# A change to a kernel

A Trainium2 kernel in Tile. Each change is traced through the code before it is run; then its result is given, and at the end why.

## The inputs

From the reference program:

~~~python
D_MODEL = 2048
BATCH = 1
SEQ = 256
DEPTH = 1
HEAD_DIM = 128
N_HEADS = D_MODEL // HEAD_DIM
N_HEADS_SB = N_HEADS // 2
N_HEADS_DIL = N_HEADS - N_HEADS_SB
D_SB = N_HEADS_SB * HEAD_DIM
D_DIL = N_HEADS_DIL * HEAD_DIM
QKV_WIDTH = 3 * (D_SB + D_DIL)
DILATED_BRANCHES = ((128, 1), (512, 4), (2048, 16))
QUERY_BLOCK = 128
D_FF = 5504
CONV_WIDTH = 3
ROPE_THETA = 10000.0
RMS_EPS = 1e-6
DEPTH_2 = 2
CHUNK = 64
Q_BLOCK = 128
MLA_HEADS = 8
QK_NOPE = 128
QK_ROPE = 64
V_HEAD = 128
Q_LORA = 512
KV_LORA = 256
MLA_WIDTH = MLA_HEADS * V_HEAD
CONV_WIDTH_2 = D_MODEL - MLA_WIDTH
CONV_GROUPS = 8
CONV_K = 31
D_FF_2 = 4 * D_MODEL
LN_EPS = 1e-5
ALPHA = (2.0 * DEPTH_2) ** 0.25
BETA = (8.0 * DEPTH_2) ** -0.25
IN_COLS = Q_LORA + KV_LORA + QK_ROPE + 2 * CONV_WIDTH_2
_drawn_inputs = setup_inputs
def setup_inputs(seed=0):
    out = dict(first_inputs(seed))
    for name, value in second_inputs(seed + 1).items():
        if name != "x":
            out[name + "_2"] = value
    return out
def setup_inputs(seed=0):
    import zlib
    import numpy as np
    out = dict(_drawn_inputs(seed))
    spreads = {}
    factors = {'conv_b': 3.392,
     'ln_in_g_2': 2.852,
     'ln_in_b_2': 2.731,
     'g_q_2': 8.0,
     'w_uq_2': 2.73,
     'g_kv_2': 8.0,
     'b_glu_2': 8.0,
     'b_dw_2': 6.101,
     'g_cln_2': 8.0,
     'b_cln_2': 8.0}
    for name, (base, spread) in spreads.items():
        noise = np.random.default_rng([zlib.crc32(name.encode()), seed]).standard_normal(out[name].shape)
        drawn = base * np.exp(spread * noise) if base else spread * noise
        out[name] = __import__('jax').numpy.asarray(drawn.astype(out[name].dtype))
    for name, factor in factors.items():
        out[name] = (out[name] * factor).astype(out[name].dtype)
    return out
~~~

## The kernel

This version passes the check below. Parts that the changes do not touch are left out, as marked.

~~~python
from contextlib import ExitStack
import numpy as np
import concourse.bass as bass
import concourse.tile as tile
from concourse import mybir
from concourse._compat import with_exitstack
F32 = mybir.dt.float32
F32R = mybir.dt.float32r
I32 = mybir.dt.int32
AF = mybir.ActivationFunctionType
ALU = mybir.AluOpType
AX = mybir.AxisListType
PSUM = bass.MemoryType.PSUM
P = 128
S = 256
D = 2048
DFF = 5504
DFF2 = 8192
RMS_EPS = 1e-6
LN_EPS = 1e-5
ALPHA = 4.0 ** 0.25
SC1 = 128 ** -0.5
SC2 = 192 ** -0.5
ROUND = 12582912.0
# ... lines 25 to 27 left out
VECS = [
# ... lines 29 to 33 left out
NV = sum(n for _, n in VECS)
NVB = -(-NV // P)
# ... lines 36 to 39 left out
    ones = np.ones((P, P))
    tri = k > q
    sbm = k < q
    def causal2(f):
        m = f(np.arange(S)[:, None], np.arange(S)[None, :])
        return np.concatenate([m[:P, :P], m[P:, :]], axis=1)
    def count(qq, kk):
        dist = qq - kk
        c = (dist <= 128).astype(np.int64) + (dist % 4 == 0) + (dist % 16 == 0)
        return np.where(dist >= 0, c, 0)
    cnt = causal2(count)
    mla = causal2(lambda qq, kk: (kk // 64) <= (qq // 64))
    inv1 = (10000.0 ** (-np.arange(0, 128, 2) / 128)).astype(np.float32)
    ang = (np.arange(S, dtype=np.float32)[:, None] * inv1[None, :]).astype(np.float64)
    cos = np.concatenate([np.cos(ang), np.cos(ang)], axis=1).reshape(2, P, 128).transpose(1, 0, 2).reshape(P, 256)
    sin = np.concatenate([-np.sin(ang), np.sin(ang)], axis=1).reshape(2, P, 128).transpose(1, 0, 2).reshape(P, 256)
    inv2 = np.broadcast_to(10000.0 ** (-np.arange(0, 64, 2) / 64), (P, 32))
    keep = [ident, ones, ones / 1024.0, np.where(mla, 0.0, -1e30), inv2]
    early = [tri, sbm, cnt, np.where(cnt > 0, 0.0, -1e30), cos, sin]
    return (np.concatenate([a.astype(np.float32) for a in keep], axis=1),
            np.concatenate([a.astype(np.float32) for a in early], axis=1))
@with_exitstack
def block_then_hybrid_kernel(ctx, tc, ins, keep, early, out, stop=99, log=None):
    nc = tc.nc
    x = ins["x"]
    cp = ctx.enter_context(tc.tile_pool(name="cp", bufs=1))
    raw_p = ctx.enter_context(tc.tile_pool(name="raw", bufs=3))
    hi_p = ctx.enter_context(tc.tile_pool(name="hi", bufs=3))
    lo_p = ctx.enter_context(tc.tile_pool(name="lo", bufs=3))
    y_p = ctx.enter_context(tc.tile_pool(name="y", bufs=12))
    w_p = ctx.enter_context(tc.tile_pool(name="w", bufs=6))
    st_p = ctx.enter_context(tc.tile_pool(name="st", bufs=24))
    acc_p = ctx.enter_context(tc.tile_pool(name="acc", bufs=5, space=PSUM))
    ms_p = ctx.enter_context(tc.tile_pool(name="ms", bufs=2, space=PSUM))
    hp_p = ctx.enter_context(tc.tile_pool(name="hp", bufs=1, space=PSUM))
    ctx.enter_context(tc.manual_schedule())
    def ytile(shape, dt, name):
        return y_p.tile(shape, dt, tag="y", name=name)
    def wtile(name="w", n=512):
        return w_p.tile([P, n], F32, tag="w", name=name)
    def stat(n=8):
        return st_p.tile([P, n], F32, tag="st", name="st")
    def bank(name="acc"):
        return acc_p.tile([P, 512], F32, tag="acc", name=name)
    def misc(name="ms"):
        return ms_p.tile([P, 512], F32, tag="ms", name=name)
    def mm(o, l, r, start, stop):
        nc.tensor.matmul(o, l, r, start=start, stop=stop)
    act = nc.scalar.activation
    stt = nc.vector.scalar_tensor_tensor
    xr = cp.tile([P, 2, D], F32, name="xr")
    kc = cp.tile([P, keep.shape[1]], F32, name="kc")
    vec = cp.tile([P, NVB * P], F32, name="vec")
    mhalf = cp.tile([P, 8], F32, name="mhalf")
    rope2 = cp.tile([P, 2, 2, 64], F32, name="rope2")
    ident = kc[:, 0:128]
    ones_row = kc[0:1, 128:256]
    mean_w = kc[:, 256:384]
    mla_m = kc[:, 384:768]
    inv2 = kc[:, 768:800]
    halfpi = cp.tile([P, 1], F32, name="halfpi")
    g0 = ytile([P, D], F32, "nat")
    nc.scalar.dma_start(out=kc[:, 0:2 * P], in_=keep[:, 0:2 * P])
    nc.scalar.dma_start(out=g0[0:1, :], in_=ins["pre_mix_gain"])
    def first_loads():
        nc.sync.dma_start(out=xr[:, 0, :], in_=x[0, 0:P, :])
        load(0)
        nc.sync.dma_start(out=xr[:, 1, :], in_=x[0, P:S, :])
        for t in range(1, LOAD):
            load(t)
        nc.sync.dma_start(out=kc[:, 2 * P:], in_=keep[:, 2 * P:])
    def spread_gain():
        for c in range(4):
            ps = misc("gps")
            mm(ps, ones_row, g0[0:1, c * 512:(c + 1) * 512], True, True)
            nc.vector.tensor_copy(gn0[:, c * 512:(c + 1) * 512], ps)
    ec = ytile([P, early.shape[1]], F32, "ec")
    ones = kc[:, 128:256]
    tri, sbm = ec[:, 0:128], ec[:, 128:256]
    dcnt, dneg = ec[:, 256:640], ec[:, 640:1024]
    cos1 = ec[:, 1024:1280].rearrange("p (t c) -> p t c", t=2)
    sin1 = ec[:, 1280:1536].rearrange("p (t c) -> p t c", t=2)
    gn0 = ytile([P, D], F32, "nat")
    vbase = {}
    stage = ytile([P, NVB, P], F32, "stage")
    r0 = 0
    vdmas = []
    for name, n in VECS:
        vbase[name] = r0
        src = ins[name]
        nd = len(src.shape)
        flat = {1: "(r p) -> r p", 2: "a (r p) -> (a r) p", 3: "a b (r p) -> (a b r) p"}[nd]
        src = src.rearrange(flat, p=P)
        done = 0
        while done < n:
            b, r = divmod(r0 + done, P)
            m = min(n - done, P - r)
            vdmas.append((stage[r:r + m, b, :], src[done:done + m, :]))
            done += m
        r0 += n
    pos_i = cp.tile([P, 2], I32, name="pos_i")
    nc.vector.memset(mhalf, -0.5)
    nc.vector.memset(halfpi, float(np.pi / 2))
    def vcol(name, i):
        c = vbase[name] + i
        return vec[:, c:c + 1]
    def load_vec(b):
        n = min(P, NV - b * P)
        ps = misc("vps")
        nc.tensor.transpose(ps[:, 0:n], stage[0:n, b, :], ident[0:n, 0:n])
        nc.vector.tensor_copy(vec[:, b * P:b * P + n], ps[:, 0:n])
    def vec_gen():
        nc.gpsimd.dma_start(out=ec, in_=early)
        for o, i in vdmas:
            nc.gpsimd.dma_start(out=o, in_=i)
        nc.gpsimd.dma_start(out=pos_i, in_=ins["positions_2"].rearrange("o (t p) -> p (o t)", p=P))
        for _ in range(12):
            yield
        for b in range(NVB):
            load_vec(b)
            yield
    def rope_tables():
        posf = stat()
        nc.vector.tensor_copy(posf[:, 0:2], pos_i)
        w = wtile("rt")
        ang, kk, r = (w[:, j * 64:(j + 1) * 64] for j in range(3))
        for t in range(2):
            nc.vector.tensor_scalar(ang[:, t * 32:(t + 1) * 32], inv2, posf[:, t:t + 1], None, ALU.mult)
        yield
        nc.vector.tensor_scalar(kk, ang, float(1 / (2 * np.pi)), ROUND, ALU.mult, ALU.add)
        nc.vector.tensor_scalar(kk, kk, ROUND, None, ALU.subtract)
        stt(r, kk, -C1, ang, ALU.mult, ALU.add)
        stt(r, kk, -C2, r, ALU.mult, ALU.add)
        stt(r, kk, -C3, r, ALU.mult, ALU.add)
        nc.vector.tensor_scalar(r, r, 3.1415925, -3.1415925, ALU.min, ALU.max)
        yield
        r3 = r.rearrange("p (t c) -> p t c", t=2)
        act(rope2[:, 1, :, 32:64], r3, AF.Sin)
        act(rope2[:, 1, :, 0:32], r3, AF.Sin, scale=-1.0)
        act(ang, r, AF.Abs)
        a3 = ang.rearrange("p (t c) -> p t c", t=2)
        act(rope2[:, 0, :, 0:32], a3, AF.Sin, scale=-1.0, bias=halfpi)
        yield
        nc.vector.tensor_copy(rope2[:, 0, :, 32:64], rope2[:, 0, :, 0:32])
        yield
    lanes = [[], [], [], [], [], [], []]
    def step_lane(n):
        ln = lanes[n]
        while ln:
            try:
                next(ln[0])
                break
            except StopIteration:
                ln.pop(0)
    owed = [0.0]
    def advance(slot, share=1.0):
        step_lane(slot)
        owed[0] = min(owed[0] + PACE[any(lanes[0:4])] * share, 2.0)
        while owed[0] >= 1.0:
            owed[0] -= 1.0
            step_lane(5)
        if slot % 2:
            step_lane(4)
            step_lane(6)
    def pause(n):
        for _ in range(n):
            yield
    def drain(*which):
        while any(lanes[w] for w in which):
            for w in which:
                step_lane(w)
    items = []
    class Item:
        bound = None
        def __init__(self, src, nk, cols, mms, begin=None, post=None, pool_lo=False):
            self.src, self.nk, self.cols, self.mms = src, nk, cols, mms
            self.begin, self.post, self.pool_lo = begin, post, pool_lo
        def load(self):
            n = self.nk * self.cols
            self.raw = raw_p.tile([P, 2048], F32, tag="raw", name="raw")
            v = self.raw[:, 0:n].rearrange("p (k c) -> p k c", k=self.nk)
            for (a, b), s in self.src:
                nc.sync.dma_start(out=v[:, :, a:b], in_=s.rearrange("(k p) c -> p k c", p=P))
        def split(self, parts):
            n = self.nk * self.cols
            if self.pool_lo:
                parts = 2
            hi = hi_p.tile([P, 2048], F32R, tag="hi", name="hi")
            lo = lo_p.tile([P, 2048], F32R, tag="lo", name="lo")
            eng = nc.gpsimd if self.pool_lo else nc.vector
            if parts == 1 or self.pool_lo:
                nc.scalar.copy(hi[:, 0:n], self.raw[:, 0:n])
            for j in range(parts):
                q = slice(j * n // parts, (j + 1) * n // parts)
                if parts > 1 and not self.pool_lo:
                    nc.scalar.copy(hi[:, q], self.raw[:, q])
                eng.tensor_sub(lo[:, q], self.raw[:, q], hi[:, q].bitcast(F32))
            self.hi = hi[:, 0:n].rearrange("p (k c) -> p k c", k=self.nk)
            self.lo = lo[:, 0:n].rearrange("p (k c) -> p k c", k=self.nk)
            self.raw = None
    LOAD, SPLIT, PACE = 5, 2, (1.0, 0.8)
    def load(t):
        if t < len(items):
            items[t].load()
    def split(t, parts=1):
        if t < len(items):
            items[t].split(parts)
    def products(t, part=None, mid=None):
        it = items[t]
        if part != 1 and it.begin:
            it.begin()
        fs = it.mms(it.hi, it.lo, part)
        for j, f in enumerate(fs):
            f()
            if part is None:
                advance(j * 4 // len(fs), it.nk * it.cols / 2048)
            if mid and j == (len(fs) - 1) // 2:
                mid()
        if part != 0:
            it.hi = it.lo = None
    def after(t):
        if items[t].post:
            items[t].post()
    def head(e, b, first=False):
        b.norm(1, 0)
        b.turn(0, 0)
        b.ready(1)
        b.turn(1, 0)
        products(e + 1, 0)
        if first:
            b.norm(0, 1)
            b.turn(0, 1)
            split(e + 2, 2)
            products(e + 1, 1)
            b.norm(1, 1)
            b.turn(1, 1)
            split(e + 3)
            load(e + 6)
            products(e + 2, 0)
        else:
            split(e + 3)
            load(e + 6)
            def mid():
                b.norm(0, 1)
                b.turn(0, 1)
            products(e + 2, 0, mid)
            b.norm(1, 1)
            def mid():
                b.turn(1, 1)
            products(e + 1, 1, mid)
        b.norm(2, 0)
        b.norm(2, 1)
        def mid():
            b.turn(2, 0)
            b.turn(2, 1)
        products(e + 2, 1, mid)
        split(e + 4)
        load(e + 7)
        b.norm(3, 0)
        b.norm(3, 1)
        split(e + 5)
        load(e + 8)
        def mid():
            b.turn(3, 0)
            b.turn(3, 1)
        products(e + 3, None, mid)
        split(e + 6)
        load(e + 9)
        products(e + 4)
        b.finish()
        after(e + 4)
    def stream(first):
        first_loads()
        spread_gain()
        first.ready(0)
        first.norm(0, 0)
        split(0, 2)
        head(-1, first, True)
        t, n = 4, len(items)
        while t < n:
            if log:
                log(t, items[t])
            load(t + LOAD)
            split(t + SPLIT)
            if t + 1 < n and items[t + 1].bound:
                e = t + 1
                b = items[e].bound
                products(t, 0)
                products(e, 0)
                items[e].post(0)
                b.ready(0)
                if e + 1 < n:
                    b.norm(0, 0)
                products(t, 1)
                products(e, 1)
                split(e + 2)
                load(e + 5)
                items[e].post(1)
                if e + 1 == n:
                    b.ready(1)
                    return
                head(e, b)
                t = e + 5
                continue
            products(t)
            after(t)
            t += 1
    def a_items(srcs, nm, aT, post, begin=None, pool_lo=False):
        st = {}
        res = []
        last = len(srcs) - 1
        for g, (src, nk) in enumerate(srcs):
            def mms(hi, lo, part, g=g, nk=nk):
                if g == 0 and part != 1:
                    st["b"] = []
                fs = []
                for m in range(nm):
                    def f(m=m):
                        if g == 0 and part != 1:
                            st["b"].append(bank())
                        b = st["b"][m]
                        a = aT(g)
                        t = slice(0, S) if part is None else slice(part * P, (part + 1) * P)
                        o = b.rearrange("p (h t) -> p h t", h=2)[:, :, t]
                        for i in range(nk):
                            c = slice(m * P, (m + 1) * P)
                            first, end = g == 0 and i == 0 and part != 1, g == last and i == nk - 1 and part != 0
                            mm(o, hi[:, i, c], a[:, i, :, t], first, False)
                            mm(o[:, 0], lo[:, i, c], a[:, i, 0, t], False, end)
                    fs.append(f)
                return fs
            res.append(Item(src, nk, nm * P, mms,
                            begin=begin if g == 0 else None,
                            post=(lambda: post(st.pop("b"))) if g == last else None, pool_lo=pool_lo))
        return res
    def b_items(srcs, cols, aT, post, begin=None, pool_lo=False, bound=None):
        st = {}
        res = []
        last = len(srcs) - 1
        for g, (src, nk) in enumerate(srcs):
            def mms(hi, lo, part, g=g, nk=nk):
                fs = []
                for tb, half in [(tb, h) for tb in (range(2) if part is None else (part,)) for h in range(2)]:
                    def f(tb=tb, half=half):
                        if g == 0 and half == 0:
                            st[tb] = bank()
                        b = st[tb][:, 0:cols]
                        a = aT(g)
                        t = slice(tb * P, (tb + 1) * P)
                        n2 = (nk + 1) // 2
                        for i in range(n2) if half == 0 else range(n2, nk):
                            first, end = g == 0 and i == 0, g == last and i == nk - 1
                            mm(b, a[:, i, 0, t], hi[:, i, :], first, False)
                            mm(b, a[:, i, 0, t], lo[:, i, :], False, False)
                            mm(b, a[:, i, 1, t], hi[:, i, :], False, end)
                    fs.append(f)
                return fs
            def done(tb=None):
                for k in range(2) if tb is None else (tb,):
                    post(k, st.pop(k))
            res.append(Item(src, nk, cols, mms, begin=begin if g == 0 else None,
                            post=done if g == last else None, pool_lo=pool_lo))
        res[-1].bound = bound
        return res
    def rows(w, c0, c1, k0, k1, step=4):
        return [([((0, c1 - c0), w[k * P:min(k + step, k1) * P, c0:c1])], min(step, k1 - k))
                for k in range(k0, k1, step)]
    def power(ms, n):
        r = stat()
        nc.gpsimd.tensor_tensor(r[:, 0:n], ms, mhalf[:, 0:n], ALU.pow)
        return r
    def rms_rstd(ss, n, width):
        t = stat()
        nc.vector.tensor_scalar(t[:, 0:n], ss, 1.0 / width, RMS_EPS, ALU.mult, ALU.add)
        return power(t[:, 0:n], n)
    def new_T(name, n):
        return [ytile([P, 4, 2, S], F32R, name) for _ in range(n)]
    def nat_vec(ap):
        t = ytile([P, D], F32, "nat")
        nc.sync.dma_start(out=t, in_=ap.partition_broadcast(P))
        return t
    def ln_stats(bn):
        mv = stat()
        nc.vector.bn_aggr(mv[:, 0:2], bn)
        t = stat()
        nc.vector.tensor_scalar(t[:, 0:1], mv[:, 1:2], LN_EPS, None, ALU.add)
        r = power(t[:, 0:1], 1)
        nc.vector.tensor_scalar(r[:, 1:2], mv[:, 0:1], r[:, 0:1], -1.0, ALU.mult, ALU.mult)
        return mv, r
    def bn_tile():
        return st_p.tile([P, 24], F32, tag="bn", name="bn")
    class Bound:
        def __init__(self, stats, gain, bias=None, cols=None):
            self.stats, self.gain, self.bias, self.cols = stats, gain, bias, cols
            self.s, self.n = {}, {}
        def ready(self, tb):
            if tb == 0:
                self.g = self.gain()
                self.b = self.bias() if self.bias else None
                hT["t"] = new_T("hT", 4)
            self.s[tb] = self.stats(tb)
        def late(self, c):
            return c >= 2 and self.cols is not None
        def norm(self, c, tb):
            cs = slice(c * 512, (c + 1) * 512)
            xc = xr[:, tb, cs]
            if self.bias:
                mv, r = self.s[tb]
                if self.late(c):
                    act(xc, xc, AF.Identity, scale=r[:, 0:1], bias=r[:, 1:2])
                else:
                    stt(xc, xc, mv[:, 0:1], self.g[:, cs], ALU.subtract, ALU.mult)
                    stt(xc, xc, r[:, 0:1], self.b[:, cs], ALU.mult, ALU.add)
                self.n[c, tb] = xc
            else:
                n = self.n[c, tb] = wtile("xn")
                if self.late(c):
                    act(n, xc, AF.Copy, scale=self.s[tb][:, 0:1])
                else:
                    stt(n, xc, self.s[tb][:, 0:1], self.g[:, cs], ALU.mult, ALU.mult)
        def turn(self, c, tb):
            src, dst = self.n.pop((c, tb)), hT["t"][c]
            t = slice(tb * P, (tb + 1) * P)
            ps = misc("tps")
            for i in range(4):
                nc.tensor.transpose(ps[:, i * P:(i + 1) * P], src[:, i * P:(i + 1) * P], ident)
            if self.late(c):
                hf = wtile("hf")
                for i in range(4):
                    g, b = self.cols(4 * c + i)
                    act(hf[:, i * P:(i + 1) * P], ps[:, i * P:(i + 1) * P], AF.Identity, scale=g, bias=b)
                h3 = hf.rearrange("p (k t) -> p k t", k=4)
                nc.vector.tensor_copy(dst[:, :, 0, t], h3)
            else:
                h3 = ps.rearrange("p (k t) -> p k t", k=4)
                nc.scalar.copy(dst[:, :, 0, t], h3)
            nc.vector.tensor_sub(dst[:, :, 1, t], h3, dst[:, :, 0, t].bitcast(F32))
        def finish(self):
            if not (self.bias and self.cols):
                return
            def gen():
                for c in (2, 3):
                    for tb in range(2):
                        xc, cs = xr[:, tb, c * 512:(c + 1) * 512], slice(c * 512, (c + 1) * 512)
                        yield
                        nc.vector.tensor_mul(xc, xc, self.g[:, cs])
                        yield
                        nc.vector.tensor_add(xc, xc, self.b[:, cs])
            lanes[6].append(gen())
    def rope(dst, src, cos, sin, nh, h, t1, t2):
        n = nh * 2 * h
        c3 = cos.rearrange("p (o c) -> p o c", o=1).to_broadcast([P, nh, 2 * h])
        s3 = sin.rearrange("p (o c) -> p o c", o=1).to_broadcast([P, nh, 2 * h])
        x3 = src.rearrange("p (n c) -> p n c", n=nh)
        a = t1[:, 0:n].rearrange("p (n c) -> p n c", n=nh)
        b = t2[:, 0:n].rearrange("p (n c) -> p n c", n=nh)
        nc.vector.tensor_mul(a, x3, c3)
        nc.vector.tensor_mul(b[:, :, 0:h], x3[:, :, h:2 * h], s3[:, :, 0:h])
        nc.vector.tensor_mul(b[:, :, h:2 * h], x3[:, :, 0:h], s3[:, :, h:2 * h])
        nc.vector.tensor_add(dst, t1[:, 0:n], t2[:, 0:n])
    def join(dst, b, scale=None):
        t = wtile("jn")
        act(t[:, 0:S], b[:, S:2 * S], AF.Copy, scale=scale or 1.0)
        if scale:
            stt(dst, b[:, 0:S], scale, t[:, 0:S], ALU.mult, ALU.add)
        else:
            nc.vector.tensor_add(dst, b[:, 0:S], t[:, 0:S])
    def head_out(on, dst, gain):
        ps = misc("ops")
        for tb in range(2):
            nc.tensor.transpose(ps[:, tb * P:(tb + 1) * P], on[:, tb * P:(tb + 1) * P], ident)
        if gain is None:
            nc.scalar.copy(dst[:, 0], ps[:, 0:S])
            nc.vector.tensor_sub(dst[:, 1], ps[:, 0:S], dst[:, 0].bitcast(F32))
        else:
            act(dst[:, 0], ps[:, 0:S], AF.Copy, scale=gain)
            stt(dst[:, 1], ps[:, 0:S], gain, dst[:, 0].bitcast(F32), ALU.mult, ALU.subtract)
    def bcast(r):
        return r.rearrange("p (t o) -> p t o", o=1).to_broadcast([P, 2, P])
    def pv(o, pT, v0, v1, den=None):
        mm(o[:, 0:P], pT[:, 0:P], v0, True, True)
        mm(o[:, P:S], pT[:, P:S], v0, True, False)
        mm(o[:, P:S], pT[:, S:384], v1, False, True)
        if den is not None:
            mm(o[:, S:S + 2], pT[:, 0:P], den, True, True)
            mm(o[:, S + 2:S + 4], pT[:, P:S], den, True, False)
            mm(o[:, S + 2:S + 4], pT[:, S:384], den, False, True)
    def p_transpose(p):
        ps, pT = misc("pps"), wtile("pT")[:, 0:384]
        for j in range(3):
            nc.tensor.transpose(ps[:, j * P:(j + 1) * P], p[:, j * P:(j + 1) * P], ident)
        nc.scalar.copy(pT, ps[:, 0:384])
        return pT
    hT = {}
    work = {}
    def sb_head(h, qk, v, dst):
        w = work["t"]
        t0, t1 = w[:, 2 * (h % 2), 0:384], w[:, 2 * (h % 2) + 1, 0:384]
        q, k = qk[:, 0:S], qk[:, S:2 * S]
        def diag(t):
            return t.rearrange("p (b q) -> p b q", q=P)[:, 0::2]
# ... lines 541 to 584 left out
    def dil_T(nat, dst, h):
        ps = misc("dps")
        for j in range(2):
            for tb in range(2):
                nc.tensor.transpose(ps[:, j * S + tb * P:j * S + (tb + 1) * P],
                                    nat[:, j, tb, h * P:(h + 1) * P], ident)
        nc.scalar.copy(dst[:, h, :], ps)
    def dil_prep(nat, dst):
        for h in range(0, 4, 2):
            dil_T(nat, dst, h)
            dil_T(nat, dst, h + 1)
            yield
# ... lines 597 to 623 left out
    def block1_qkv():
# ... lines 625 to 627 left out
        def qk_post(s, part):
            def post(b):
                if part == 0:
                    vt["sbqk", s] = ytile([P, 4, 2 * S], F32, "sbqk")
                for m in range(4):
                    join(vt["sbqk", s][:, m, part * S:(part + 1) * S], b[m], SC1 if part == 0 else None)
            return post
        def v_post(key, s, then):
            def post(tb, b):
                if s == 0 and tb == 0:
                    vt[key] = ytile([P, 2, 2, 512], F32, "v")
                nc.scalar.copy(vt[key][:, s, tb], b)
                if tb == 1:
                    then(s)
            return post
        def sb_go(s):
            if s == 0:
                work["t"] = ytile([P, 4, 512], F32, "work")
            mixT[s] = new_T("mixT", 1)[0]
            for h in range(4):
                lanes[2 * (h % 2)].append(sb_head(4 * s + h, vt["sbqk", s][:, h], vt["v"][:, s], mixT[s][:, h]))
        def dil_go(s):
            mixT[2 + s] = new_T("mixT", 1)[0]
            vt["dT", s] = ytile([P, 4, 2 * S], F32, "dT")
            drain(0, 2)
            lanes[0].append(dil_prep(vt["nat", s], vt["dT", s]))
            for h, n in ((1, 1), (2, 3), (3, 4)):
                lanes[h].append(pause(n))
            for h in range(4):
                lanes[h].append(dil_head(4 * s + h, vt["dT", s], vt["vd"][:, s], mixT[2 + s][:, h]))
        def rope_post(s, part):
            def post(tb, b):
                if part == 0 and tb == 0:
                    vt["nat", s] = ytile([P, 2, 2, 512], F32, "qk")
                rope(vt["nat", s][:, part, tb], b, cos1[:, tb], sin1[:, tb], 4, 64, wtile("r1"), wtile("r2"))
            return post
        def grp(i):
            return rows(w, i * 512, (i + 1) * 512, 0, 16)
# ... lines 666 to 673 left out
    def block1_out():
        w = ins["w_out"][0]
        f = {}
        def begin():
            f["m"] = [ytile([P, D], F32, "mix") for _ in range(2)]
            f["ss"] = stat()
        def begin_b():
            drain(0, 1, 2, 3)
            f["g"] = nat_vec(ins["post_mix_gain"][0])
            f["g2"] = nat_vec(ins["pre_ffn_gain"][0])
        def post_a(c):
            def post(tb, b):
                nc.scalar.copy(f["m"][tb][:, c * 512:(c + 1) * 512], b)
            return post
        def stats(tb):
            sq, t = stat(), stat()
            add_rms(tb, f, lambda c, xc, mc: act(mc, xc, AF.Square, accum_out=sq[:, c:c + 1]))
            nc.vector.reduce_sum(t[:, 0:1], sq[:, 0:4], AX.X)
            return rms_rstd(t[:, 0:1], 1, D)
        def grp(c, k0, k1, post, **kw):
            k = k0 // 4
            items.extend(b_items(rows(w, c * 512, (c + 1) * 512, k0, k1), 512, lambda g: mixT[k + g], post, **kw))
        for c in range(3):
            grp(c, 0, 12, post_a(c), begin=begin if c == 0 else None)
        for c in range(3):
            grp(c, 12, 16, add_post(f, c, True), begin=begin_b if c == 0 else None)
        grp(3, 0, 16, add_post(f, 3, False), bound=Bound(stats, lambda: f["g2"],
                                                     cols=lambda k: (vcol("pre_ffn_gain", k), 0.0)))
    def add_post(f, c, more):
        def post(tb, b):
            mc = f["m"][tb][:, c * 512:(c + 1) * 512]
            a = f["ss"][:, 4 * tb + c:4 * tb + c + 1]
            if more:
                nc.vector.tensor_add(mc, mc, b)
                act(wtile("sq"), mc, AF.Square, accum_out=a)
            else:
                act(wtile("sq"), b, AF.Square, accum_out=a)
                nc.vector.tensor_copy(mc, b)
        return post
    def add_rms(tb, f, each):
        t = stat()
        nc.vector.reduce_sum(t[:, 0:1], f["ss"][:, 4 * tb:4 * tb + 4], AX.X)
        r = rms_rstd(t[:, 0:1], 1, D)
        for c in range(4):
            cs = slice(c * 512, (c + 1) * 512)
            mc, xc = f["m"][tb][:, cs], xr[:, tb, cs]
            stt(mc, mc, r[:, 0:1], f["g"][:, cs], ALU.mult, ALU.mult)
            nc.vector.tensor_add(xc, xc, mc)
            each(c, xc, mc)
    yT = {}
    def block1_ffn():
# ... lines 725 to 727 left out
            def post(b):
                cols = [j0 + j for j in range(n)] + [43 + j0 + j for j in range(n)]
                ts = [wtile("c3") for _ in cols]
                us, cs = [t[:, 0:S] for t in ts], [t[:, S:2 * S] for t in ts]
                for u, k in zip(us, b):
                    nc.scalar.copy(u, k[:, S:2 * S])
                for u, k in zip(us, b):
                    nc.vector.tensor_add(u, u, k[:, 0:S])
                def gen():
                    for u, c, i in zip(us, cs, cols):
                        act(c, u, AF.Identity, scale=vcol("conv_w", 172 + i), bias=vcol("conv_b", i))
                    for d in (1, 2):
                        for u, c, i in zip(us, cs, cols):
                            stt(c[:, d:S], u[:, 0:S - d], vcol("conv_w", 86 * (2 - d) + i), c[:, d:S],
                                ALU.mult, ALU.add)
                    yield
                    ds = []
                    for j in range(n):
                        i = j0 + j - base
                        if i % 4 == 0:
                            yT[i // 4] = new_T("yT", 1)[0]
                        ds.append(yT[i // 4][:, i % 4])
                    for j in range(n):
                        act(cs[j], cs[j], AF.Gelu_apprx_tanh)
                    for j in range(n):
                        nc.vector.tensor_mul(cs[j], cs[j], cs[n + j])
                    for j in range(n):
                        nc.scalar.copy(ds[j][:, 0], cs[j])
                    for j in range(n):
                        nc.vector.tensor_sub(ds[j][:, 1], cs[j], ds[j][:, 0].bitcast(F32))
                    yield
                lanes[4].append(gen())
            return post
        def post_a(c):
            def post(tb, b):
                if tb == 0 and c == 0:
                    f["m"] = [ytile([P, D], F32, "f") for _ in range(2)]
                nc.scalar.copy(f["m"][tb][:, c * 512:(c + 1) * 512], b)
            return post
        def begin_b():
            drain(4)
            f["ss"] = stat()
            f["g"] = nat_vec(ins["post_ffn_gain"][0])
            f["gn"] = nat_vec(ins["ln_in_g_2"])
            f["bn"] = nat_vec(ins["ln_in_b_2"])
        def stats(tb):
            bn = bn_tile()
            add_rms(tb, f, lambda c, xc, mc: nc.vector.bn_stats(bn[:, 6 * c:6 * c + 6], xc))
            return ln_stats(bn)
        for part, (p0, p1) in enumerate(((0, 24), (24, 43))):
# ... lines 778 to 785 left out
            for c in range(4):
                items.extend(b_items(rows(wd, c * 512, (c + 1) * 512, p0, p1), 512, lambda g: yT[g],
                                     add_post(f, c, True) if part else post_a(c),
                                     begin=((begin_b if part else lambda: drain(4)) if c == 0 else None),
                                     bound=Bound(stats, lambda: f["gn"], lambda: f["bn"],
                                                 lambda k: (vcol("ln_in_g_2", k), vcol("ln_in_b_2", k)))
                                     if part and c == 3 else None))
    def layer(l):
        w_in, w_uq, w_ukv, w_out = (ins[n][l] for n in ("w_in_2", "w_uq_2", "w_ukv_2", "w_out_2"))
# ... lines 795 to 797 left out
        def conv_gen(p, h):
            c = v["c"]
            bk = hp_p.tile([P, 2, S], F32, tag="hp", name="hp")
# ... lines 801 to 844 left out
            def post(b):
                if p == 0:
                    v["c"] = ytile([P, 8, S], F32, "c")
                h = wtile("h").rearrange("p (e t) -> p e t", e=2)
                ts = [wtile("glu") for _ in range(2)]
                us = [ts[m % 2][:, (m // 2) * S:(m // 2 + 1) * S] for m in range(4)]
                for m in range(4):
                    nc.scalar.copy(us[m], b[m][:, S:2 * S])
                for m in range(4):
                    nc.vector.tensor_add(us[m], us[m], b[m][:, 0:S])
                def gen():
                    for e in range(2):
                        act(us[2 + e], us[2 + e], AF.Sigmoid, bias=vcol("b_glu_2", l * 16 + 8 + 2 * p + e))
                    yield
                    for e in range(2):
                        stt(h[:, e], us[e], vcol("b_glu_2", l * 16 + 2 * p + e), us[2 + e], ALU.add, ALU.mult)
                    lanes[5].append(conv_gen(p, h))
                    if p == 3:
                        lanes[5].append(cln_gen())
                    yield
                lanes[4].append(gen())
            return post
        def pairs(post):
            st = {}
            def each(tb, b):
                st[tb] = b
                if tb == 1:
                    post([st.pop(0), st.pop(1)])
            return each
# ... lines 874 to 898 left out
        def cq_post(b):
            v["cqT"] = ytile([P, 4, 2, S], F32R, "cqT")
            lanes[0].append(low_rank_T(b, 4, "g_q_2", l * 4, v["cqT"]))
# ... lines 902 to 909 left out
            def gen():
                yield
                ps = misc("krp")
                for tb in range(2):
                    nc.tensor.transpose(ps[:, tb * P:(tb + 1) * P], kr[:, tb * P:(tb + 1) * P], ident)
                nc.scalar.copy(v["rT"][:, 4], ps[:, 0:S])
                yield
            lanes[1].append(low_rank_T(b, 2, "g_kv_2", l * 2, v["ckvT"]))
            lanes[4].append(gen())
        def uq_items(s):
            st = {}
            res = []
            for g in range(2):
                def mms(hi, lo, part, g=g):
                    fs = []
                    a = lambda i: v["cqT"][:, 2 * g + i]
                    for m in range(4):
                        def f(m=m):
                            if g == 0:
                                st.setdefault("b", []).append(bank())
                            b = st["b"][m]
                            c = slice(192 * m, 192 * m + P)
                            for i in range(2):
                                first, end = g == 0 and i == 0, g == 1 and i == 1
                                mm(b, hi[:, i, c], a(i).rearrange("p h t -> p (h t)"), first, False)
                                mm(b[:, 0:S], lo[:, i, c], a(i)[:, 0], False, end)
                        fs.append(f)
                    def fr():
                        if g == 0:
                            st["r"] = bank()
                        for i in range(2):
                            h4 = hi[:, i].rearrange("p (h c) -> p h c", h=4)[:, :, P:192]
                            l4 = lo[:, i].rearrange("p (h c) -> p h c", h=4)[:, :, P:192]
                            for tb in range(2):
                                o = st["r"][:, tb * S:(tb + 1) * S]
                                t = slice(tb * P, (tb + 1) * P)
                                mm(o, a(i)[:, 0, t], h4, g == 0 and i == 0 and tb == 0, False)
                                mm(o, a(i)[:, 0, t], l4, False, False)
                                mm(o, a(i)[:, 1, t], h4, False, g == 1 and i == 1 and tb == 1)
                    fs.append(fr)
                    return fs
                def post():
                    v["QK", s] = ytile([P, 4, 2 * S], F32, "QK")
                    for m in range(4):
                        join(v["QK", s][:, m, 0:S], st["b"][m])
                    qr = wtile("qr")
                    for tb in range(2):
                        rope(qr[:, tb * S:(tb + 1) * S], st["r"][:, tb * S:(tb + 1) * S],
                             rope2[:, 0, tb], rope2[:, 1, tb], 4, 32, wtile("r1"), wtile("r2"))
                    def gen():
                        yield
                        ps = misc("qrp")
                        for pr in range(2):
                            for tb in range(2):
                                nc.tensor.transpose(ps[:, pr * S + tb * P:pr * S + (tb + 1) * P],
                                                    qr[:, tb * S + pr * P:tb * S + (pr + 1) * P], ident)
                        nc.scalar.copy(v["rT"][:, 2 * s:2 * s + 2], ps.rearrange("p (a t) -> p a t", a=2))
                        yield
                    lanes[4].append(gen())
                    st.clear()
                res.append(Item([((0, 768), w_uq[g * S:(g + 1) * S, 768 * s:768 * (s + 1)])], 2, 768, mms,
                                begin=(lambda: drain(0)) if s == 0 and g == 0 else None,
                                post=post if g == 1 else None, pool_lo=True))
            return res
        def ukv_item(s):
            def mms(hi, lo, part):
# ... lines 976 to 978 left out
                    def f(m=m):
                        b = bank()
                        c = slice(256 * m, 256 * m + P)
                        for i in range(2):
                            mm(b, hi[:, i, c], a[:, i].rearrange("p h t -> p (h t)"), i == 0, False)
                            mm(b[:, 0:S], lo[:, i, c], a[:, i, 0], False, i == 1)
                        join(v["QK", s][:, m, S:2 * S], b)
                    fs.append(f)
                for tb in range(2):
                    def f(tb=tb):
                        if s == 0 and tb == 0:
                            v["V"] = ytile([P, 2, 2, 512], F32, "V")
                        b = bank()
                        t = slice(tb * P, (tb + 1) * P)
                        for i in range(2):
                            h4 = hi[:, i].rearrange("p (h c) -> p h c", h=4)[:, :, P:S]
                            l4 = lo[:, i].rearrange("p (h c) -> p h c", h=4)[:, :, P:S]
                            mm(b, a[:, i, 0, t], h4, i == 0, False)
                            mm(b, a[:, i, 0, t], l4, False, False)
                            mm(b, a[:, i, 1, t], h4, False, i == 1)
                        nc.scalar.copy(v["V"][:, s, tb], b)
                    fs.append(f)
                return fs
            def post():
                drain(4)
                if s == 0:
                    v["heads"] = 0
                    work["t"] = ytile([P, 4, 512], F32, "work")
                mixT[s] = new_T("mixT", 1)[0]
                for h in range(4):
                    lanes[h].append(pause(h // 2))
                    lanes[h].append(mla_head(4 * s + h))
# ... lines 1011 to 1038 left out
        def acc_post(part, c):
            def post(tb, b):
                if part == 2 and c == 0:
                    v["st", tb] = bn_tile()
                xc = xr[:, tb, c * 512:(c + 1) * 512]
                if part == 0:
                    stt(xc, xc, ALPHA, b, ALU.mult, ALU.add)
                else:
                    nc.vector.tensor_add(xc, xc, b)
                if part == 2:
                    nc.vector.bn_stats(v["st", tb][:, 6 * c:6 * c + 6], xc)
            return post
        def load_gb(g, b):
            def f():
                drain(4, 5, 6)
                assert not any(lanes)
                v["gn"], v["bn"] = nat_vec(ins[g][l]), nat_vec(ins[b][l])
            return f
        stats = lambda tb: ln_stats(v["st", tb])
        def gb(n):
            return (stats, lambda: v["gn"], lambda: v["bn"],
                    lambda k: (vcol(n + "_g_2", l * 16 + k), vcol(n + "_b_2", l * 16 + k)))
        def u_items(p):
            srcs = []
            for k in range(0, 16, 4):
                kr = slice(k * P, (k + 4) * P)
                srcs.append(([((0, S), w_in[kr, 832 + p * S:832 + (p + 1) * S]),
                              ((S, 2 * S), w_in[kr, 1856 + p * S:1856 + (p + 1) * S])], 4))
            return a_items(srcs, 4, aT, u_post(p), pool_lo=p > 0)
        items.extend(u_items(0))
        items.extend(u_items(1))
        items.extend(b_items(rows(w_in, 512, 832, 0, 16), 320, aT, pairs(ckv_post), pool_lo=True))
        items.extend(b_items(rows(w_in, 0, 512, 0, 16), 512, aT, pairs(cq_post), pool_lo=True))
# ... lines 1072 to 1077 left out
        def until_heads(n):
            while v["heads"] < n:
                for k in range(4):
                    step_lane(k)
        def out_begin():
            drain(0, 1, 2, 3, 4, 6)
        def out_items(k0, k1, part, c, **kw):
            items.extend(b_items(rows(w_out, c * 512, (c + 1) * 512, k0, k1), 512, lambda g: mixT[k0 // 4 + g],
                                 acc_post(part, c), **kw))
# ... lines 1087 to 1090 left out
        for c in range(4):
            out_items(8, 16, 2, c, begin=load_gb("ln1_g_2", "ln1_b_2") if c == 0 else None,
                      bound=Bound(*gb("ln1")) if c == 3 else None)
        def up_post(i0):
            def post(b):
                d4 = yT[i0 // 4] = new_T("yT", 1)[0]
                ts = [wtile("f2") for _ in b]
                us, ys = [t[:, 0:S] for t in ts], [t[:, S:2 * S] for t in ts]
                for u, k in zip(us, b):
                    nc.scalar.copy(u, k[:, S:2 * S])
                for u, k in zip(us, b):
                    nc.vector.tensor_add(u, u, k[:, 0:S])
                def gen():
                    for u, y in zip(us, ys):
                        stt(y, u, 0.0, u, ALU.max, ALU.mult)
                    for m, y in enumerate(ys):
                        nc.scalar.copy(d4[:, m, 0], y)
                    for m, y in enumerate(ys):
                        nc.vector.tensor_sub(d4[:, m, 1], y, d4[:, m, 0].bitcast(F32))
                    yield
                lanes[4].append(gen())
            return post
        def last_out(c, tb):
            xc = xr[:, tb, c * 512:(c + 1) * 512]
            nc.sync.dma_start(out=out[0, tb * P:(tb + 1) * P, c * 512:(c + 1) * 512], in_=xc)
        class Last(Bound):
            def ready(self, tb):
                self.g, self.b = self.gain(), self.bias()
                self.s[tb] = self.stats(tb)
                for c in range(4):
                    Bound.norm(self, c, tb)
                    last_out(c, tb)
            def late(self, c):
                return False
        for part in range(2):
# ... lines 1126 to 1128 left out
            for c in range(4):
                bound = None
                if part and c == 3:
                    bound = (Last if l else Bound)(*gb("ln2"))
                items.extend(b_items(rows(w2, c * 512, (c + 1) * 512, 32 * part, 32 * part + 32), 512,
                                     lambda g: yT[g], acc_post(2 * part, c),
                                     begin=(load_gb("ln2_g_2", "ln2_b_2") if part else lambda: drain(4, 6))
                                     if c == 0 else None, bound=bound))
    block1_qkv()
    block1_out()
# ... lines 1139 to 1145 left out
    def stats0(tb):
        w = ytile([P, D], F32, "sq0")
        act(w, xr[:, tb], AF.Square, accum_out=ss0[:, tb:tb + 1])
        return rms_rstd(ss0[:, tb:tb + 1], 1, D)
# ... lines 1150 to 1156 left out
_INS = ["x", "pre_mix_gain", "post_mix_gain", "pre_ffn_gain", "post_ffn_gain", "w_in", "sb_out_gain",
# ... lines 1158 to 1160 left out
def kernel(**inputs):
# ... lines 1162 to 1165 left out
    for name in _INS:
        a = np.ascontiguousarray(inputs[name])
        arrays[f"in_{name}_dram"] = a
        ins[name] = nc.dram_tensor(f"in_{name}_dram", a.shape, mybir.dt.from_np(a.dtype), kind="ExternalInput").ap()
    cst = []
    for name, a in zip(("keep", "early"), constants()):
        a = np.ascontiguousarray(a)
        arrays[f"in_{name}_dram"] = a
        cst.append(nc.dram_tensor(f"in_{name}_dram", a.shape, F32, kind="ExternalInput").ap())
    out = nc.dram_tensor("out_0_dram", (1, S, D), F32, kind="ExternalOutput").ap()
# ... lines 1176 to 1180 left out
~~~

## The check

Each version is built for the chip and then run in the instruction-level simulator with its race detector on. The run must end, and the outputs must be finite and agree with the reference within bounds. A version can fail by a data race, a semaphore race, a deadlock, NaN or inf, wrong values, a read of memory that it has not written, or a refusal by the build. The simulator fills memory that was never written with NaN and refuses most reads of bytes that still belong to an earlier tile. Tile gives a tile its slot at its first write; tiles of one tag take their slots in the order in which the code first writes them, while other ready work may be reordered; a deadlock over slots is found when the kernel is built.

## Change 1, to the kernel above

~~~diff
--- before.py
+++ after.py
@@ -237,7 +237,7 @@
             self.hi = hi[:, 0:n].rearrange("p (k c) -> p k c", k=self.nk)
             self.lo = lo[:, 0:n].rearrange("p (k c) -> p k c", k=self.nk)
             self.raw = None
-    LOAD, SPLIT, PACE = 5, 2, (1.0, 0.8)
+    LOAD, SPLIT, SKEW, PACE = 5, 2, 3, (1.1, 0.9)
     def load(t):
         if t < len(items):
             items[t].load()
@@ -321,19 +321,21 @@
                 log(t, items[t])
             load(t + LOAD)
             split(t + SPLIT)
-            if t + 1 < n and items[t + 1].bound:
-                e = t + 1
+            e = t + SKEW - 1
+            if e < n and items[e].bound:
                 b = items[e].bound
-                products(t, 0)
+                for k in range(t, e):
+                    products(k, 0)
                 products(e, 0)
                 items[e].post(0)
                 b.ready(0)
                 if e + 1 < n:
                     b.norm(0, 0)
-                products(t, 1)
-                products(e, 1)
-                split(e + 2)
-                load(e + 5)
+                for k in range(t, e + 1):
+                    products(k, 1)
+                    if k < e:
+                        split(k + 3)
+                        load(k + 6)
                 items[e].post(1)
                 if e + 1 == n:
                     b.ready(1)
~~~

### Trace

1. The diff, hunk by hunk.
- The constants line adds `SKEW = 3` and moves `PACE` from (1.0, 0.8) to (1.1, 0.9). `PACE` sets how often `advance` steps lane 5 (conv work, bank tag "hp").
- The condition in `stream` becomes `e = t + SKEW - 1`, that is e = t + 2 in place of t + 1.
- Part 0 now runs over items t, t+1 and e. Part 1 runs over the same three, with `split(k + 3)` and `load(k + 6)` after k = t and k = t+1. Tags touched: "raw" (3), "hi" (3), "lo" (3), "acc" (5).
- `items[e].post(0)`, `items[e].post(1)`, `b.ready` and `head(e, b)` stay as they were.

2. Is anything read before it is split? At the top of the trip `load(t + 5)` and `split(t + 2)` run, so items t, t+1 and t+2 hold hi/lo, exactly three slots. Part 0 of all three reads them. `products(k, 1)` ends with `it.hi = it.lo = None`, and only then does `split(t + 3)` write a fourth hi, into the slot of item t. Next `split(t + 4)` takes the slot of t+1. With e = t + 2 the splits reach e+2 and the loads reach t+7 = e+5. The old code reached `split(e + 2)` and `load(e + 5)`. `head` then needs e+1 and e+2 split and goes on with `split(e + 3)`, `load(e + 6)`. No item is skipped or split twice.

3. Do the raw slots close on themselves? The load of t+5 takes the slot of raw t+2, which the `split(t + 2)` right after it frees. The load of t+6 takes that of t+3, already split. The load of t+7 follows `split(t + 4)`. For its raw slot the DMA waits on Scalar and Vector work (GpSimd in place of Vector for the subtraction of `pool_lo` items) that does not wait on that DMA, so no cycle arises over these slots.

4. Can the loop step past a bound item? After `head`, t becomes e+5, and the trigger needs the next bound item at t+2 or later. The bound items sit at the ends of long runs: the FFN down projection, the attention output and `w2` with 8 items per column block. Each bound item is approached by t += 1 and is met at t = e-2.

5. Which items are now treated as plain predecessors? The old branch ran t = e-1 in halves without `after(t)`. The new branch runs e-2 and e-1 in halves, and calls only `items[e].post`. So the question is whether e-2 or e-1 ever carries a `post` or a `begin`. In `b_items`, `post=done if g == last else None`, so only the last item of a column group has one. `products(k, 0)` still calls `begin`.

6. block1_out: `grp(3, 0, 16, ...)` gives rows 0, 4, 8, 12, four items. The bound one is g=3, so e-2 is g=1 and e-1 is g=2. Neither has a post. Their banks were allocated at g=0 with part None. This trip is sound.

7. block1_ffn part 1: k from 24 to 43 in steps of 4 gives 24, 28, 32, 36, 40, five items. e-2 is g=2. Sound. The `w2` groups, `32 * part` to `32 * part + 32`, give eight items, and e-2 is g=5. Sound.

8. Attention output: `out_items(8, 16, 2, c, ..., bound=Bound(*gb("ln1")) if c == 3 else None)`. `rows(..., 8, 16)` gives k = 8 and 12, two items. With c = 3, e is g=1 and e-1 is g=0. So e-2 is g=1 of c = 2, the last item of that group, and it does carry `done`. In the old code t was g=0 of c = 3, with no post, and c = 2 finished in an earlier trip through `after(t)`.

9. Does any other line call that post? The branch calls `products(k, 0)`, `products(k, 1)`, `items[e].post(0)`, `items[e].post(1)` and `head`, whose only `after` is `after(e + 4)`. It then sets `t = e + 5` and continues. `products` never calls `post`. So `acc_post(2, 2)` never runs for either tb.

10. What is lost? Two things: `nc.vector.tensor_add(xc, xc, b)` for columns 1024:1536 of `xr`, and `nc.vector.bn_stats(v["st", tb][:, 6 * c:6 * c + 6], xc)` with c = 2, that is columns 12:18 of the bn tile. The tile is made at c = 0 by `bn_tile()`, [P, 24]. Columns 0:6 and 6:12 are written by c = 0 and 1, and 18:24 by `items[e].post`. Columns 12:18 have no other writer.

11. Who reads them? `b.ready(0)` calls `self.stats(tb)`, which is `ln_stats(v["st", tb])`, and there `nc.vector.bn_aggr(mv[:, 0:2], bn)` reads all 24 columns. Six of them were never written under this tile. The "bn" tag has 24 buffers. Two tiles came from block1_ffn, so these bytes are either fresh (NaN filled) or still an earlier tile's, which the simulator refuses. Either way it is a read of memory this tile has not written. If it were allowed through, NaN would go into `mv`, then into `xr` in `norm`.

12. Do the two banks of c = 2 cause an earlier stop? `st` keeps the two bank objects, since `st.pop(k)` never runs. A release depends on a tile's accessors, and the last accessor is the last matmul. Objects such as `f["m"]` are likewise held by closures in `items` long after use. The live count at this point is two banks for c = 2 and two for c = 3, four of five. No slot cycle follows from the printed lines.

13. Accumulation flags: each tb of a b item has its own bank, with `first` only at g=0, i=0. Interleaving part 0 of c = 2 with part 0 of c = 3 therefore touches different banks. The PSUM page of the Trainium skill makes a `first_mm` clear bits only in the bank that holds its output, so the running sums survive.

14. `PACE`: `owed` is capped at 2.0 and lane 5 steps a little more often. `conv_gen` and `cln_gen` are partly left out, so their inner slot order cannot be judged. `load_gb` drains 4, 5 and 6 and asserts empty lanes before the c = 0 items.

15. Weighing: splits, loads and banks hold. The missing post at the two-item attention output group is certain on every schedule, in layer 0 first. The first symptom to expect is `bn_aggr` reading columns 12:18 that nothing wrote. NaN reported downstream is the near alternative, and the lost residual add comes behind both.

Verdict before the run: it reads memory that it has not written, or goes out of bounds (chance of passing: 3 in 100).

### Result

The version read memory that it had not written, or went out of bounds.

~~~text
RuntimeError: Attempt to read data for sbuf tensor bn_11463 (id: 1149) accessed memory that's partially uninitialized
~~~

## Trying a fix

Steps 8 to 11 of the trace already found this fault. The tensor `bn_11463` is a tile of `bn_tile()`, partially uninitialized in columns 12:18, which `bn_aggr` reads. The repair must supply the skipped predecessor `post` per token block, before `b.ready` for that block.

~~~diff
--- before.py
+++ after.py
@@ -327,4 +327,6 @@
                 for k in range(t, e):
                     products(k, 0)
+                    if items[k].post:
+                        items[k].post(0)
                 products(e, 0)
                 items[e].post(0)
@@ -335,4 +337,6 @@
                     products(k, 1)
                     if k < e:
+                        if items[k].post:
+                            items[k].post(1)
                         split(k + 3)
                         load(k + 6)
~~~

Both token blocks of column group 2 now get their `tensor_add` and `bn_stats`, each after that block's last matmul and before its statistics are read. `done(tb)` pops only its own bank, so part 1 still finds `st[1]`. At most four of the five accumulation banks are live, and the split order is unchanged. The remaining risk lies in `PACE` and the left-out lane code, which the failed run may not have reached. Chance of passing: 90 in 100.

The patched version passed the check.

The pass confirms that calling the predecessor's `post` for each half cures the fault, for the check; the patched version was not run on a chip. It keeps the three-item window and the new `PACE`. The two hunks were tested only together, so neither is proven alone. The same calls could be written with one loop up to e in each part. Both forms pass a token block to `post`, which fits `done` in `b_items`; the `post` of `a_items` takes no argument, so an item of that kind inside the window would need its own handling.

## Why change 1 failed

The deciding rule comes from the code: every `post` that writes what `b.ready(tb)` reads has to be called for that tb first. Before the change, e was t + 1, so at the attention output the only item run in halves ahead of e was g = 0 of c = 3, which has no `post`; c = 2 had already closed through `after(t)`.

A chip would be harmed too (not run): by the code, the statistics would use stale bytes, and `xr` columns 1024:1536 would lack what this part of the projection adds.

The trace in hindsight. The forecast was right, by the right cause. Steps 8 and 9 decided it, and steps 10 and 11 carried it to `bn_aggr`. Recounted and holding: four, five, eight and two items per column group, columns 12:18 of 24, four of five banks.

The failing run settles step 11's open alternative: the bytes were reported as uninitialized, not as another tile's. Step 14 left the slot order of `conv_gen` and `cln_gen` open; the patched version keeps the new `PACE` and passed, so that doubt closes for the check. The residual add that step 10 names as lost is made again in the patched version.

To carry over. When a loop's lookahead to a special item grows, recount the shortest group in front of that item and check that every item now inside the window still has its begin and its post called before the first reader of what the post writes.
